# A change to a kernel

A Trainium2 kernel in raw Bass. Each change is traced through the code before it is run; then its result is given, and at the end why.

## The inputs

From the reference program:

~~~python
D_MODEL = 1024
BATCH = 1
SEQ = 256
DEPTH = 2
HEAD_DIM = 64
Q_BLOCK = 128
ROPE_THETA = 10000.0
NORM_EPS = 1e-6
A_HEADS = 8
A_KV_HEADS = 2
IDX_HEADS = 4
IDX_DIM = 64
DSA_TOPK = 256
B_HEADS = 8
B_KV_HEADS = 2
SWA_WINDOW = 128
C_HEADS = 8
C_KV_HEADS = 2
CMP_STRIDE = 16
CMP_LEN = 2 * CMP_STRIDE
CMP_HIDDEN = 128
SLC_BLOCK = 64
SLC_TOPN = 16
NSA_WINDOW = 512
D_HEADS = 8
Q_LORA = 256
KV_LORA = 128
NOPE_DIM = 64
ROPE_DIM = 32
V_DIM = 64
N_EVEN = (DEPTH + 1) // 2
N_ODD = DEPTH // 2
AB_SPLITS = (A_HEADS * HEAD_DIM, A_KV_HEADS * HEAD_DIM, A_KV_HEADS * HEAD_DIM, IDX_HEADS * IDX_DIM, IDX_DIM, IDX_HEADS, A_HEADS * HEAD_DIM, B_HEADS * HEAD_DIM, B_KV_HEADS * HEAD_DIM, B_KV_HEADS * HEAD_DIM, B_HEADS * HEAD_DIM)
AB_COLS = sum(AB_SPLITS)
AB_WIDTH = (A_HEADS + B_HEADS) * HEAD_DIM
CD_SPLITS = (C_HEADS * HEAD_DIM,) + (C_KV_HEADS * HEAD_DIM,) * 6 + (C_HEADS * 3, C_HEADS * HEAD_DIM, Q_LORA, KV_LORA, ROPE_DIM, D_HEADS * V_DIM)
DEPTH_2 = 1
N_MOD = 6
def setup_inputs(seed=0):
    out = dict(first_inputs(seed))
    for name, value in second_inputs(seed + 1).items():
        if name != "x":
            out[name + "_2"] = value
    return out
def setup_inputs(seed=0):
    import zlib
    import numpy as np
    out = dict(_drawn_inputs(seed))
    spreads = {}
    factors = {'a_qk_norm': 8.0,
     'a_kidx_norm': 3.982,
     'b_qk_norm': 8.0,
     'b_sinks': 64.0,
     'cd_norm': 4.69,
     'c_q_norm': 8.0,
     'c_k_norm': 8.0,
     'c_cmp_pe': 4.367,
     'd_q_lat_norm': 8.0,
     'd_kv_lat_norm': 7.853,
     'd_nope_norm': 8.0,
     'd_rope_norm': 8.0,
     'norm1_g_2': 40.739,
     'lambda_q1_2': 8.0,
     'lambda_k1_2': 8.0,
     'lambda_q2_2': 3.318,
     'lambda_k2_2': 8.0,
     'subln_g_2': 200.0,
     'pool_scale_2': 4.389,
     'norm2_g_2': 24.718,
     'b_router_group_2': 44.443,
     'b_router_expert_2': 48.363,
     'final_g_2': 25.505}
    for name, (base, spread) in spreads.items():
        noise = np.random.default_rng([zlib.crc32(name.encode()), seed]).standard_normal(out[name].shape)
        drawn = base * np.exp(spread * noise) if base else spread * noise
        out[name] = jnp.asarray(drawn.astype(out[name].dtype))
    for name, factor in factors.items():
        out[name] = (out[name] * factor).astype(out[name].dtype)
    return out
~~~

## The kernel

This version passes the check below. Parts that the changes do not touch are left out, as marked.

~~~python
import math
from contextlib import ExitStack
import numpy as np
import concourse.bass as bass
from concourse import mybir
P = 128
D = 1024
SEQ = 256
NT = SEQ // P
KD = D // P
HD = 64
NEG = -1.0e30
REMOVED = -3.0e38
EPS = 1e-6
TOPK_ROUNDS = min(256, SEQ // 4) // 8
N_CMP = SEQ // 16 - 1
# ... lines 17 to 41 left out
CONST_SIZES = [("ident", P), ("cos64", NT * 64), ("sin64", NT * 64), ("cos32", NT * 32), ("sin32", NT * 32),
# ... lines 43 to 54 left out
CO, CO_N = offsets(CONST_SIZES)
SM, SM_N = offsets(SMALL_SIZES)
UNITS = ([("B", g, t) for t in range(NT) for g in range(2)] + [("A", g, t) for t in range(NT) for g in range(2)],
         [("S", g, t) for t in range(NT) for g in range(2)] + [("W", g, t) for t in range(NT) for g in range(2)],
         [("D", g, t) for t in range(NT) for g in range(2)],
# ... lines 60 to 62 left out
def build(nc, x, ab_w, ab_out_w, cd_w, cmp_w1, cmp_w2, uq_w, ukv_w, cd_out_w, ada_w, ada_b, in_w, pool_mt, pool_w,
          router_w, out_w, norm_rows, gate_w, up_w, down_w, consts, smalls, out):
    F32, BF16, U8 = mybir.dt.float32, mybir.dt.bfloat16, mybir.dt.uint8
    ALU, ACT, AX = mybir.AluOpType, mybir.ActivationFunctionType, mybir.AxisListType
    ctx = ExitStack()
    with ctx:
        def sb(name, shape, dt=F32):
            return ctx.enter_context(nc.sbuf_tensor(name, shape, dt))
# ... lines 71 to 85 left out
        def upto(name, n):
            return sem(name), before_stage.get(name, 0) + n
        def sem(name):
            name = stage_of.get(name, name)
            if name not in made:
                made[name] = ctx.enter_context(nc.semaphore("s_" + name))
            return made[name]
        ring = [sb(f"ring{i}", [P, SLOT]) for i in range(SLOTS)]
        X = sb("X", [P, NT, D])
        hT = sb("hT", [P, KD, SEQ])
        Y = sb("Y", [P, NT, AB_N])
        MOD = sb("MOD", [P, 6, D])
        QT = sb("QT", [P, 16, SEQ])
        PB = sb("PB", [P, 2, 1024])
        PTB = sb("PTB", [P, 2, 2, 512])
        C = sb("C", [P, CO_N])
# ... lines 102 to 110 left out
        nmx = sb("nmx", [P, 24 * 4])
        sm = sb("sm", [P, 24 * 4])
        rc = sb("rc", [P, 24 * 4])
        sk = sb("sk", [P, 24 * 4])
        top8 = sb("top8", [P, 8])
# ... lines 116 to 123 stand in the diff
        share = sb("share", [P, P])
        RW = sb("RW", [P, KD, 36])
        cs = sb("cs", [P, 2, KD])
        WT = sb("WT", [P, NT, NE])
        banks = ctx.enter_context(nc.psum_tensor("banks", [P, 8, 512], F32))
        bank = [banks[:, i, :] for i in range(8)]
# ... lines 130 to 133 left out
        extra = sb("extra", [P, D])
        def const(name, rows=P):
            a, n = CO[name]
            return C[0:rows, a:a + n]
        def small(name, rows=P):
            a, n = SM[name]
            return SMB[0:rows, a:a + n]
        ident = const("ident")
        scrA = PB[:, :, :].rearrange("p a n -> p (a n)")
        scrB = PTB[:, :, :, :].rearrange("p a b n -> p (a b n)")
        Dq = hT[:, :, :].rearrange("p k n -> p (k n)")[:, 0:1536].rearrange("p (t n) -> p t n", t=NT)
# ... lines 145 to 150 stand in the diff
            return QT[:, 13:15, :] if c < 7 else hT[:, 6:8, :]
        qt_flat = QT[:, :, :].rearrange("p a n -> p (a n)")
        def part(a, n, k=1):
            return qt_flat[:, a:a + n].rearrange("p (k n) -> p k n", k=k)
        scratch = [(scrA, scrB), (qt_flat[:, 0:2048], qt_flat[:, 2048:4096])]
# ... lines 156 to 178 left out
        add_cols("about", ab_out_w, D)
        add_cols("cdin", cd_w, CD_N)
        chunks.append(("cmpw", [(0, SLOT, 32, cmp_w1)], ("cmp_hid", 1)))
        chunks.append(("lat", [(0, 1536, 2, rows(uq_w, 2)), (1536, 1024, 1, rows(ukv_w, 1)),
# ... lines 183 to 185 left out
        add_cols("cdout", cd_out_w, D)
        chunks.append(("rows", [(0, D, 1, norm_rows[:, 0:1]), (D, D, 1, norm_rows[:, 2:3])], ("final_row", 1)))
        add_cols("win", in_w, 2048)
        add_ada(10, 11)
        chunks.append(("pool", [(0, 2048, 8, pool_mt), (2048, 512, 4, pool_w), (2560, D, 1, norm_rows[:, 1:2])],
                       ("G_rows", 2)))
        add_ada(11, 12)
        add_cols("wout", out_w, D)
# ... lines 194 to 237 left out
        def gathered_weight(e, j):
            if (e, j) == (2, 2):
                return lambda c: (X[:, 0, :], X[:, 1, :], SMB[:, KD:KD + D], extra[:, :])[c]
            if (e, j) == (3, 0):
                return lambda k: hT[:, 2 * k:2 * k + 2, :].rearrange("p a n -> p (a n)") if k < 4 else \
                    Y[:, (k - 4) // 2, D + 512 * (k % 2):D + 512 * (k % 2) + 512]
# ... lines 244 to 258 left out
        def _(sp):
            def load_x(t):
                sp.dma_start(X[:, t, :], x[t * P:(t + 1) * P, :]).then_inc(sem(f"ld_x{t}"), 16)
            load_x(0)
            sp.dma_start(C[:, 0:P], consts[:, 0:P]).then_inc(sem("ld_id"), 16)
            sp.dma_start(SMB[:, 0:KD], smalls[:, 0:KD]).then_inc(sem("ld_col"), 16)
            load_x(1)
            for i, (name, parts, _) in enumerate(chunks):
                if name == "abin1":
                    sp.dma_start(C[:, P:CO_N], consts[:, P:CO_N]).then_inc(sem("ld_c"), 16)
# ... lines 269 to 272 left out
                for off, n, k, src in parts:
                    dst = ring[i % SLOTS][:, off:off + n].rearrange("p (k n) -> p k n", k=k)
                    sp.dma_start(dst, src).then_inc(sem(f"slot{i % SLOTS}"), 16)
# ... lines 276 to 303 left out
            sp.dma_start(mod_flat[:, D:5 * D].rearrange("p (k n) -> p k n", k=KD), srcs[1](2)).then_inc(sem("ahead1"), 16)
# ... lines 305 to 331 left out
            with sp.If(crowded == 0):
                gate3, down2 = srcs[0](3), srcs[2](2)
                sp.wait_ge(*upto("x_in", 2))
                sp.dma_start(X[:, :, :], down2[:, 0:2, :]).then_inc(sem("ahead2"), 16)
                sp.dma_start(SMB[:, KD:KD + D].unsqueeze(1), down2[:, 2:3, :]).then_inc(sem("ahead2"), 16)
                sp.dma_start(extra[:, :].unsqueeze(1), down2[:, 3:4, :]).then_inc(sem("ahead2"), 16)
# ... lines 338 to 351 left out
            for t in range(NT):
                sp.wait_ge(*upto("out", t + 1))
                sp.dma_start(out[t * P:(t + 1) * P, :], X[:, t, :]).then_inc(sem("st"), 16)
# ... lines 355 to 361 left out
        def _(pool):
            pool.memset(mhalf[:, :], -0.5).then_inc(sem("half"), 1)
            pool.wait_ge(*upto("half", 1))
            for n, (name, a, k) in enumerate(ROOTS):
                r = N_CMP if name == "kc" else P
                pool.wait_ge(*upto("ms", n + 1))
                pool.tensor_tensor(rs[0:r, a:a + k], st2[0:r, a:a + k], mhalf[0:r, a:a + k], ALU.pow)\
                    .then_inc(sem("root"), 1)
                if name in ("dh0", "dh1"):
# ... lines 371 to 374 left out
                    pool.tensor_tensor(q3, q3, small("gain_dq").unsqueeze(1).to_broadcast([P, 8, 96]), ALU.mult)\
                        .then_inc(sem("l_gain"), 1)
                    pool.tensor_tensor(k3[:, :, 0:64], k3[:, :, 0:64],
                                       small("gain_dk").unsqueeze(1).to_broadcast([P, 8, 64]), ALU.mult)\
                        .then_inc(sem("l_gain"), 1)
        @block.scalar
        def _(act):
            def sumsq(src, dst, name, scratch):
                act.activation(scratch, src, ACT.Square, accum_out=dst).then_inc(sem(name), 1)
            def turned_rows(tag, t, col=None):
                act.wait_ge(*upto(tag + "_T", 2 * t + 1))
                ts = slice(t * P, (t + 1) * P)
                if col is None:
                    act.activation(hT[:, 0:4, ts], bank[4 + 2 * t][:, :].rearrange("p (k n) -> p k n", k=4), ACT.Copy)\
# ... lines 389 to 391 left out
                for k in range(4):
                    ins = act.activation(hT[:, k, ts], bank[4 + 2 * t][:, k * P:(k + 1) * P], ACT.Copy,
                                         scale=SMB[:, a + k:a + k + 1])
                ins.then_inc(sem(tag + "_Ta"), 1)
            def evac_cols(tag, total, own=None):
                for c in range(-(-total // 512)):
                    n = min(512, total - 512 * c)
                    act.wait_ge(*upto(tag + "_mm", 2 * c + 1))
                    act.activation(Y[:, 0, 512 * c:512 * c + n], bank[(2 * c) % 4][:, 0:n], ACT.Copy)\
                       .then_inc(sem(tag + "_Pa"), 1)
                    if own is not None and c >= own:
                        act.wait_ge(*upto(tag + "_Pv", c))
                        act.wait_ge(*upto(tag + "_mm", 2 * c + 2))
                        act.activation(Y[:, 1, 512 * c:512 * c + n], bank[(2 * c + 1) % 4][:, 0:n], ACT.Copy)\
                           .then_inc(sem(tag + "_Pv"), 1)
                    yield c
            def squares_of_x(name, t):
                sumsq(X[:, t, :], st[:, t:t + 1], name + "_ss", Y[:, t, D:2 * D])
            exps = [0]
            def exp_unit(u):
# ... lines 412 to 416 left out
                scale = 96 ** -0.5 if kind == "D" else 0.125
# ... lines 418 to 423 left out
            def evac_PT(u):
# ... lines 425 to 428 left out
                act.activation(PTB[:, u % 2, 0:nb, :], banks[:, 4:4 + nb, :], ACT.Copy).then_inc(sem("ptA"), 1)
            def attention(part, ada=lambda u: None, after=lambda u: None):
# ... lines 431 to 433 left out
                for u in range(lo, hi):
                    evac_PT(u)
                    c = ada(u)
                    if c is not None:
                        act.wait_ge(*upto("ada_mm", c + 1))
                        act.activation(ada_part(c), bank[7][:, :], ACT.Copy).then_inc(sem("ada_p"), 1)
# ... lines 440 to 449 left out
            act.activation(cs[:, 1, :], small("c_col"), ACT.Silu).then_inc(sem("c_e"), 1)
# ... lines 451 to 455 left out
            for t in range(NT):
                act.wait_ge(*upto("abin_Pa" if t == 0 else "abin_Pv", 6))
                z = Y[:, t, AB["za"]:AB["za"] + 1024]
                act.activation(z, z, ACT.Silu).then_inc(sem("ab_z"), 1)
            for j in range(0, 7, 2):
                act.wait_ge(*upto("abq_T", j + 1))
                n = 2 if j < 6 else 1
                act.activation(QT[:, 2 * j:2 * j + n, :], bank[4 + j % 4][:, 0:256 * n], ACT.Copy)\
# ... lines 464 to 480 left out
            for t in range(NT):
                act.wait_ge(*upto("cdin_Pa" if t == 0 else "cdin_Pv", 6))
                z = Y[:, t, CD["zc"]:CD["zc"] + 1024]
                act.activation(z, z, ACT.Silu).then_inc(sem("cd_z"), 1)
            for j in range(0, 5, 2):
                act.wait_ge(*upto("cdq_T", j + 1))
                act.activation(QT[:, 2 * j:2 * j + (2 if j < 4 else 1), :], bank[4 + j % 4][:, 0:512 if j < 4 else 256],
                               ACT.Copy).then_inc(sem("cdq_Ta"), 1)
# ... lines 489 to 495 stand in the diff
                act.activation(Dk[:, 0, :].rearrange("p (h d) -> p h d", h=8)[:, 4 * half:4 * half + 4, 0:64],
                               b3[:, :, 0:64], ACT.Copy).then_inc(sem("d_a"), 1)
                act.activation(Dv[:, 0, 256 * half:256 * half + 256].rearrange("p (h d) -> p h d", h=4),
                               b3[:, :, 64:128], ACT.Copy).then_inc(sem("d_a"), 1)
            act.wait_ge(*upto("kc_raw", 1))
            act.activation(kcv[0:N_CMP, 2, :], kcv[0:N_CMP, 0, :], ACT.Square).then_inc(sem("kc_sq"), 1)
            act.wait_ge(*upto("uq_mm", 2))
            act.activation(Dq[:, 0, 0:512], bank[0][:, :], ACT.Copy).then_inc(sem("d_a"), 1)
            act.activation(Dq[:, 0, 512:768], bank[1][:, 0:256], ACT.Copy).then_inc(sem("d_a"), 1)
# ... lines 505 to 507 left out
                act.activation(gates[:, t, :], gates[:, t, :], ACT.Exp, scale=-1.0)\
                   .then_inc(sem("cd_ez"), 1)
            for t in range(NT):
                act.wait_ge(*upto("c_shift", t + 1))
# ... lines 512 to 521 stand in the diff
                act.activation(Dsq[:, t, 768:1280].rearrange("p (h d) -> p h d", h=8),
                               Dk[:, t, :].rearrange("p (h d) -> p h d", h=8)[:, :, 0:64], ACT.Square)\
                   .then_inc(sem("d_sq"), 1)
            act.wait_ge(*upto("c_done", 2))
            attention(1)
            for j in range(0, 8, 2):
                act.wait_ge(*upto("dq_T", j + 1))
                act.activation(QT[0:96, 2 * j:2 * j + 2, :], bank[4 + j % 4][0:96, :], ACT.Copy)\
# ... lines 530 to 541 left out
            for j in range(0, 4, 2):
                act.wait_ge(*upto("eq_T", j + 1))
                act.activation(QT[:, 2 * j:2 * j + 2, :], bank[4 + j % 4][:, :], ACT.Copy).then_inc(sem("eq_Ta"), 1)
# ... lines 545 to 561 left out
            def silu_gates(e, first=False):
                for c in range(FC):
# ... lines 564 to 566 left out
                    act.activation(sig[:, c, :], bank[c][:, 0:SEQ], ACT.Silu).then_inc(sem("hid_e"), 1)
            def take_tokens(q, half):
# ... lines 569 to 571 left out
                act.activation(XG[q % 2][:, 4 * half:4 * half + 4, :],
                               bank[0][:, :].rearrange("p (k n) -> p k n", k=4), ACT.Copy).then_inc(sem("g_xc"), 1)
            def gathered_silu(e):
# ... lines 575 to 577 left out
                act.activation(SIG, bank[1][0:64, 0:256], ACT.Silu).then_inc(sem("g_sig"), 1)
            def take_hidden(e):
# ... lines 580 to 582 left out
                act.activation(HG, bank[3][:, 0:128], ACT.Copy).then_inc(sem("g_hc"), 1)
# ... lines 584 to 587 left out
            with act.If(crowded == 0):
# ... lines 589 to 593 left out
                for b in range(4):
                    act.wait_ge(*upto("sums", b + 1))
                    sumsq(bank[4 + b][:, :], st[:, b:b + 1], "sum_ss", Y[:, b // 2, D + 512 * (b % 2):D + 512 * (b % 2) + 512])
# ... lines 597 to 604 left out
        def _(v):
            count = {}
            def go(ins, name):
                ins.then_inc(sem(name), 1)
                count[name] = count.get(name, 0) + 1
            def link(ins, name="dve"):
                go(ins, name)
                v.wait_ge(*upto(name, count[name]))
            roots = [0]
            def means(k, scale, rws=P, a=0, eps=EPS):
                go(v.tensor_scalar(st2[0:rws, a:a + k], st[0:rws, a:a + k], scale, eps, ALU.mult, ALU.add), "ms")
            def rooted():
                roots[0] += 1
                v.wait_ge(*upto("root", roots[0]))
            def root(k, scale, rws=P):
                means(k, scale, rws)
                rooted()
            def turned_rows(tag, t, col=None):
                v.wait_ge(*upto(tag + "_T", 2 * t + 2))
                dst = hT[:, 4:8, t * P:(t + 1) * P]
                src = bank[5 + 2 * t][:, :].rearrange("p (k n) -> p k n", k=4)
                if col is None:
                    go(v.tensor_copy(dst, src), tag + "_Tv")
                else:
                    a = SM[col][0]
                    go(v.tensor_tensor(dst, src, bc_dim(SMB[:, a + 4:a + 8], 4, P), ALU.mult), tag + "_Tv")
# ... lines 631 to 644 left out
            def add_x(tag, j, gate=None, scale=None):
# ... lines 646 to 648 left out
                src = bank[j % 4][:, :]
                if gate is not None:
                    link(v.tensor_tensor(tmp[:, :], src, MOD[:, gate, cols], ALU.mult))
                    src = tmp[:, :]
# ... lines 653 to 664 left out
            def heads(ap, n, d=HD):
                return ap.rearrange("p (h d) -> p h d", h=n)
            def bc_heads(ap, n, d=HD, rws=P):
                return ap.unsqueeze(1).to_broadcast([rws, n, d])
            def bc_dim(ap, n, d=HD, rws=P):
                return ap.unsqueeze(2).to_broadcast([rws, n, d])
# ... lines 671 to 707 left out
            def post(u):
                kind, g, t = ALL_UNITS[u]
                o = slice(4 * u, 4 * u + 4)
# ... lines 711 to 724 left out
                if kind == "E":
                    link(v.tensor_tensor(heads(tmp[:, :], 4, 128), heads(bank[6][:, :], 4, 128),
                                         bc_dim(rc[:, o], 4, 128), ALU.mult))
                    link(v.tensor_tensor(Y[:, t, 256 * g:256 * g + 256], tmp[:, 0:256], tmp[:, 256:512], ALU.add), "post")
                    return
                link(v.tensor_tensor(heads(tmp[:, 0:256], 4), heads(bank[6][:, 0:256], 4), bc_dim(rc[:, o], 4), ALU.mult))
                if kind == "D":
                    z = Y[:, t, CD["zd"] + 256 * g:CD["zd"] + 256 * g + 256]
                    link(v.tensor_tensor(z, z, tmp[:, 0:256], ALU.mult), "post")
                    return
                got = tmp[:, 0:256].rearrange("p (g n) -> p g n", g=2)
# ... lines 736 to 762 left out
            def ada_rows(u):
                c = ada_during(u)
                if c is not None:
                    ada(c)
                    if c == 10:
                        arrived(v, "pool")
                        link(v.scalar_tensor_tensor(out=MOD[:, 4, :], in0=MOD[:, 4, :], scalar=1.0,
                                                    in1=weights("pool")[:, 2560:2560 + D], op0=ALU.add, op1=ALU.mult),
                             "G_rows")
            def latent_sums(t):
                v.wait_ge(*upto("d_sq", 2 * t + 2))
                sq = Dsq[:, t, 0:768].rearrange("p (h d) -> p h d", h=8)
                go(v.tensor_reduce(st[:, 0:8], sq[:, :, 0:64], AX.X, ALU.add), "dve")
                link(v.tensor_reduce(st[:, 8:16], sq[:, :, 64:96], AX.X, ALU.add))
                go(v.tensor_reduce(st[:, 16:24], heads(Dsq[:, t, 768:1280], 8), AX.X, ALU.add), "dve")
                link(v.tensor_scalar(st[:, 8:16], st[:, 8:16], 2.0, None, ALU.mult))
                means(24, 1.0 / HD)
            def latent_norm(t):
                q3, k3 = heads(Dq[:, t, :], 8), heads(Dk[:, t, :], 8)
                rooted()
                go(v.tensor_tensor(q3[:, :, 0:64], q3[:, :, 0:64], bc_dim(rs[:, 0:8], 8), ALU.mult), "dve")
                go(v.tensor_tensor(q3[:, :, 64:96], q3[:, :, 64:96], bc_dim(rs[:, 8:16], 8, 32), ALU.mult), "dve")
                v.wait_ge(*upto("dve", count["dve"]))
                link(v.tensor_tensor(k3[:, :, 0:64], k3[:, :, 0:64], bc_dim(rs[:, 16:24], 8), ALU.mult), "l_norm")
            def latent_rope(t):
                q3, k3 = heads(Dq[:, t, :], 8), heads(Dk[:, t, :], 8)
                go(v.tensor_copy(k3[:, :, 64:96], bc_heads(Y[:, t, CD["kr"]:CD["kr"] + 32], 8, 32)), "dve")
                v.wait_ge(*upto("l_gain", 2 * t + 2))
                rope(q3[:, :, 64:96], 8, tab("cos32", t, 32), tab("sin32", t, 32), 32,
                     heads(Drope[0], 8), heads(Drope[1], 8), "d_scr")
# ... lines 793 to 796 left out
            def heads_normed(t):
                v.wait_ge(*upto("esub_sq", t + 1))
                o = slice(4 * t, 4 * t + 4)
                link(v.tensor_reduce(st[:, o], heads(Y[:, t, 2048:2560], 4, 128), AX.X, ALU.add))
                means(4, 1.0 / 128, a=4 * t)
                rooted()
                link(v.tensor_scalar(rs[:, o], rs[:, o], 1.0 - LAMBDA_INIT, None, ALU.mult))
                z = heads(Y[:, t, 0:512], 4, 128)
                link(v.tensor_tensor(z, z, bc_dim(rs[:, o], 4, 128), ALU.mult))
                link(v.tensor_tensor(z, z, bc_heads(small("subln"), 4, 128), ALU.mult), "esub")
# ... lines 807 to 812 left out
            for t in range(NT):
                turned_rows("abx", t, "ab_col")
            v.wait_ge(*upto("ld_s", 16))
            v.wait_ge(*upto("ld_id", 16))
            v.wait_ge(*upto("ld_c", 16))
# ... lines 818 to 823 stand in the diff
            evac_cols("abin", AB_N, range(3))
            for t in range(NT):
                v.wait_ge(*upto("ab_sq", t + 1))
                link(v.tensor_reduce(st[:, 21 * t:21 * t + 21], heads(scratch[t][0][:, 0:1344], 21), AX.X, ALU.add))
                means(21, 1.0 / HD, a=21 * t)
            for t in range(NT):
                rooted()
                v.wait_ge(*upto("abin_Pa" if t == 0 else "abin_Pv", 4))
                z = heads(Y[:, t, 0:1344], 21)
                link(v.tensor_tensor(z, z, bc_dim(rs[:, 21 * t:21 * t + 21], 21), ALU.mult))
                gain_heads(Y[:, t, 0:1344], "gain_ab", (8, 8, 2, 2, 1))
                rope(heads(Y[:, t, 0:1600], 25), 25, tab("cos64", t, 64), tab("sin64", t, 64), 64,
                     *(heads(a[:, 0:1600], 25) for a in scratch[t]), "ab_scr")
# ... lines 837 to 839 left out
            for t in range(NT):
                go(v.tensor_copy(tmp[:, P * t:P * t + P].rearrange("p (a d) -> p a d", a=2),
                                 Y[:, t, AB["ki"]:AB["ki"] + 64].unsqueeze(1).to_broadcast([P, 2, 64])), "ki2")
            for j in range(1, 7, 2):
                v.wait_ge(*upto("abq_T", j + 1))
                go(v.tensor_copy(QT[:, 2 * j:2 * j + 2, :], bank[4 + j % 4][:, :]), "abq_Tv")
# ... lines 846 to 851 left out
            def index_sum(t):
                K, wi, work = P * (t + 1), Y[:, t, AB["wi"]:AB["wi"] + 4], index_scores(t)
                v.wait_ge(*upto("idx_r", 2 * t + 2))
                for h in range(4):
                    src = index_relu(t, h % 2)[:, h // 2, :]
                    if h == 0:
                        link(v.tensor_scalar(work, src, wi[:, 0:1], None, ALU.mult))
                    else:
                        link(v.scalar_tensor_tensor(out=work, in0=src, scalar=wi[:, h:h + 1], in1=work, op0=ALU.mult, op1=ALU.add))
# ... lines 861 to 880 left out
            for t in range(NT):
                v.wait_ge(*upto("cd_sq", t + 1))
                sq, s0 = scratch[t][0], st[:, 15 * t:15 * t + 15]
                go(v.tensor_reduce(s0[:, 0:12], heads(sq[:, 0:768], 12), AX.X, ALU.add), "dve")
                go(v.tensor_reduce(s0[:, 12:13], sq[:, 768:800], AX.X, ALU.add), "dve")
                go(v.tensor_reduce(s0[:, 13:14], sq[:, 800:1056], AX.X, ALU.add), "dve")
                link(v.tensor_reduce(s0[:, 14:15], sq[:, 1056:1184], AX.X, ALU.add))
# ... lines 888 to 890 left out
                means(15, 1.0 / HD, a=15 * t)
            for t in range(NT):
                rooted()
                r0 = rs[:, 15 * t:15 * t + 15]
                z = heads(Y[:, t, 0:768], 12)
                link(v.tensor_tensor(z, z, bc_dim(r0[:, 0:12], 12), ALU.mult))
# ... lines 897 to 904 left out
                rope(kr.unsqueeze(1), 1, tab("cos32", t, 32), tab("sin32", t, 32), 32,
                     *(a[:, 0:32].unsqueeze(1) for a in scratch[t]), None)
                rope(z, 12, tab("cos64", t, 64), tab("sin64", t, 64), 64,
                     *(heads(a[:, 0:768], 12) for a in scratch[t]), "cd_scr")
            for j in range(1, 6, 2):
                v.wait_ge(*upto("cdq_T", j + 1))
                if j < 5:
                    go(v.tensor_copy(QT[:, 2 * j:2 * j + 2, :], bank[4 + j % 4][:, :]), "cdq_Tv")
                else:
                    a = SM["qlat_col"][0]
                    for k in range(2):
                        go(v.tensor_scalar(QT[:, 10 + k, :], bank[5][:, 256 * k:256 * k + 256], SMB[:, a + k:a + k + 1],
# ... lines 917 to 919 left out
            link(v.tensor_scalar(QT[:, 8, :], QT[:, 8, :], SMB[:, a:a + 1], None, ALU.mult), "kvlat")
            pe = small("pe")
            cin = QT[:, 6:8, :].rearrange("p g (n l) -> p g n l", l=16)
            cmp_x = [scrB[:, 1024 * half:1024 * half + 512].rearrange("p (g n l) -> p g n l", g=2, l=16)
                     for half in range(2)]
            go(v.memset(cmp_x[1][:, :, 15, :], 0.0), "cmp_in")
            for half in range(2):
                for g in range(2):
                    n = 16 - half
# ... lines 929 to 947 stand in the diff
            for half in range(2):
                v.wait_ge(*upto("ukv_mm", half + 3))
                b3 = bank[6 + half][:, :].rearrange("p (h d) -> p h d", h=4)
                go(v.tensor_copy(heads(Dk[:, 1, :], 8)[:, 4 * half:4 * half + 4, 0:64], b3[:, :, 0:64]), "d_v")
                go(v.tensor_copy(heads(Dv[:, 1, 256 * half:256 * half + 256], 4), b3[:, :, 64:128]), "d_v")
# ... lines 953 to 956 left out
                v.wait_ge(*upto("cd_z", t + 1))
                link(v.tensor_scalar(gates[:, t, :], gates[:, t, :], 1.0, None, ALU.add))
                link(v.reciprocal(gates[:, t, :], gates[:, t, :]))
            cm = CO["cmpmask"][0]
            for t in range(NT):
# ... lines 962 to 971 stand in the diff
                link(v.tensor_tensor(pc[:, :, 0:N_CMP], pc[:, :, 0:N_CMP], bc_dim(s0[:, 0:8], 8, N_CMP), ALU.subtract), "c_shift")
                v.wait_ge(*upto("c_exp", t + 1))
                link(v.tensor_reduce(s0[:, 8:16], pc[:, :, 0:N_CMP], AX.X, ALU.add))
                link(v.tensor_scalar(s0[:, 8:16], s0[:, 8:16], 1e-30, None, ALU.max))
                link(v.reciprocal(s0[:, 16:24], s0[:, 8:16]))
                link(v.tensor_tensor(s0[:, 16:24], s0[:, 16:24],
                                     gates[:, t, :].rearrange("p (h j) -> p h j", j=3)[:, :, 0], ALU.mult))
            for t in range(NT):
                v.wait_ge(*upto("c_pv", t + 1))
                link(v.tensor_tensor(heads(Y[:, t, 0:512], 8), heads(bank[6 + t][:, :], 8), bc_dim(st[:, 24 * t + 16:24 * t + 24], 8), ALU.mult), "c_done")
            attention(1, latents_during)
            for j in range(1, 8, 2):
                v.wait_ge(*upto("dq_T", j + 1))
                go(v.tensor_copy(QT[0:96, 2 * j:2 * j + 2, :], bank[4 + j % 4][0:96, :]), "dq_Tv")
# ... lines 986 to 989 left out
            for i in range(2):
                link(v.tensor_tensor_reduce(tmp[:, 0:64], SMB[:, a + 128 * i:a + 128 * i + 64],
# ... lines 992 to 997 left out
            link(v.scalar_tensor_tensor(out=MOD[:, 1, :], in0=MOD[:, 1, :], scalar=1.0, in1=weights("rows")[:, 0:D],
                                        op0=ALU.add, op1=ALU.mult), "G_rows")
            add_and_norm("cdout", "e1", "e1x", rows_=(1, 0))
            link(v.tensor_scalar(MOD[:, 0, :], weights("rows")[:, D:2 * D], math.sqrt(D), None, ALU.mult), "final_row")
            evac_cols("win", 2048, range(2))
            for t in range(NT):
                v.wait_ge(*upto("win_Pa" if t == 0 else "win_Pv", 2))
                rope(heads(Y[:, t, 0:1024], 16)[:, :, 0:16], 16, tab("cosE", t, 16), tab("sinE", t, 16), 16,
                     heads(scrA[:, 0:256], 16), heads(scrB[:, 0:256], 16), "e_rope")
                v.wait_ge(*upto("e_rope", t + 1))
            evac_cols("win", 2048, (2, 3))
            for j in range(1, 4, 2):
                v.wait_ge(*upto("eq_T", j + 1))
                go(v.tensor_copy(QT[:, 2 * j:2 * j + 2, :], bank[4 + j % 4][:, :]), "eq_Tv")
            for g in range(4):
                v.wait_ge(*upto("pool_d", g + 1))
                go(v.tensor_copy(QT[:, 8 + g, :], bank[g][:, 0:SEQ]), "pool_dv")
# ... lines 1015 to 1025 left out
            def each(ap, n):
                return ap.unsqueeze(2).to_broadcast([P, NT, n])
            def first_best(vals, n, hot, sc):
                link(v.tensor_reduce(st[:, 0:2], vals, AX.X, ALU.max))
                link(v.tensor_tensor(sc, vals, each(st[:, 0:2], n), ALU.is_equal))
                link(v.tensor_tensor(sc, sc, rank[:, 0:n].unsqueeze(1).to_broadcast([P, NT, n]), ALU.mult))
                link(v.tensor_reduce(st[:, 2:4], sc, AX.X, ALU.max))
# ... lines 1033 to 1040 left out
            link(v.tensor_tensor(masked, masked, ghot.unsqueeze(3).to_broadcast([P, NT, 4, 8]), ALU.mult))
            link(v.tensor_reduce(el, masked.rearrange("p t g e -> p t e g"), AX.X, ALU.add))
# ... lines 1043 to 1047 left out
            def by_group(out, vals):
                return v.tensor_tensor(out[:, :, :].rearrange("p t (g e) -> p t g e", g=4),
                                       vals.unsqueeze(2).to_broadcast([P, NT, 4, 8]),
                                       ghot.unsqueeze(3).to_broadcast([P, NT, 4, 8]), ALU.mult)
# ... lines 1052 to 1056 left out
            link(v.tensor_reduce(st[:, 4:6], hot2, AX.X, ALU.add))
# ... lines 1058 to 1062 left out
            def add_experts(t):
                v.wait_ge(*upto("gated", 2 * t + 2))
                v.tensor_tensor(X[:, t, :], X[:, t, :], yacc[t], ALU.add).then_inc(sem("res"), 1)
# ... lines 1066 to 1080 left out
            def quad(a, q):
                return a[:, :, 4 * q:4 * q + 4].unsqueeze(3).to_broadcast([P, NT, 4, CAP])
# ... lines 1083 to 1162 left out
        def _(pe):
# ... lines 1164 to 1249 left out
            def finish_unit(u, hi, c):
# ... lines 1251 to 1256 left out
                for kb in range(nb):
                    for h in range(4):
                        ins = pe.transpose(bank[4 + kb][:, h * P:(h + 1) * P],
                                           PB[:, u % 2, h * K + kb * P:h * K + kb * P + P], ident)
# ... lines 1261 to 1306 left out
            kinds = [pair(AB["qa0"], j) for j in range(4)] + [pair(AB["qb0"], j) for j in range(4)] + \
                [tr(AB["ka"]), tr(AB["kb"]), tr(AB["qi"]), tr(AB["qi"] + 128), [tmp[:, P * t:P * t + P] for t in range(NT)]]
# ... lines 1309 to 1314 left out
            for t in range(NT):
                K = P * (t + 1)
                for h in range(4):
                    r = slice(64 * (h % 2), 64 * (h % 2) + 64)
                    ins = pe.matmul(bank[2 * t + h % 2][:, (h // 2) * SEQ:(h // 2) * SEQ + K],
                                    QT[r, 10 + h // 2, t * P:(t + 1) * P], QT[r, 12, 0:K], start=True, stop=True)
# ... lines 1321 to 1329 left out
            project("about", D, first_outputs)
# ... lines 1331 to 1342 left out
            cin = [scrB[:, 1024 * half:1024 * half + 512].rearrange("p (n l) -> p n l", l=16) for half in range(2)]
            for l in range(0, 32, 2):
                half = l // 16
                for odd in range(2):
                    for i in range(2):
                        r, o = slice(64 * i, 64 * i + 64), 64 * i + 32 * odd
# ... lines 1349 to 1351 left out
            arrived(pe, "lat")
            lat = weights("lat")
            for t in range(NT):
                for half in range(2):
                    pe.matmul(bank[4 + 2 * t + half][:, :], QT[:, 8, t * P:(t + 1) * P],
                              lat[:, 1536 + 512 * half:2048 + 512 * half], start=True, stop=True)\
                      .then_inc(sem("ukv_mm"), 1)
            pe.wait_ge(*upto("cmp_c", 1))
# ... lines 1360 to 1371 stand in the diff
                    for k in range(2):
                        ins = pe.matmul(bank[b][:, 0:cols.stop - cols.start], QT[:, 10 + k, t * P:(t + 1) * P],
                                        uq[:, k, cols], start=(k == 0), stop=(k == 1))
# ... lines 1375 to 1407 stand in the diff
            pe.wait_ge(*upto("d_scr", 2))
            transposes("dq", [sum(heads96[2 * i:2 * i + 2], []) for i in range(8)],
                       lambda j: pe.wait_ge(*upto("post", U0[2])) if j == 2 else None)
            pe.wait_ge(*upto("dq_Ta", 4))
            pe.wait_ge(*upto("dq_Tv", 4))
# ... lines 1413 to 1416 left out
            project("cdout", D, second_outputs)
# ... lines 1418 to 1434 left out
            for t in range(NT):
                for g in range(4):
                    ins = pe.matmul(bank[6 + t][:, 128 * g:128 * g + 128], QT[:, 8 + g, t * P:(t + 1) * P],
# ... lines 1438 to 1445 left out
            project("wout", D, third_outputs)
            rows_ready = normed_rows("moe", "mx")
            for t in range(NT):
# ... lines 1449 to 1455 left out
                for c in range(2):
                    ins = pe.matmul(bank[4 + 2 * t + c][:, :], ident, X[:, t, 512 * c:512 * c + 512], start=True, stop=False)
# ... lines 1458 to 1488 left out
            def gather(q, half):
# ... lines 1490 to 1494 left out
                for k in range(4):
                    for t in range(NT):
                        ins = pe.matmul(bank[0][:, P * k:P * k + P], Y[:, t, 4 * half + k:D:KD], SEL[:, t, :],
# ... lines 1498 to 1672 left out
~~~

## The check

Each version is built for the chip and then run in the instruction-level simulator with its race detector on. The run must end, and the outputs must be finite and agree with the reference within bounds. A version can fail by a data race, a semaphore race, a deadlock, NaN or inf, wrong values, a read of memory that it has not written, or a refusal by the build. The simulator fills memory that was never written with NaN and refuses most reads of bytes that still belong to an earlier tile. The race detector takes semaphore waits and drains, with what follows from them, as order. Queue order serves between TensorE's matmuls and transposes, except in the row-tile case below; on another engine it does not order a compute instruction's write after an earlier compute instruction's read, whatever the distance. It also counts as data races, when nothing orders them, two engines on one PSUM bank and 32-partition quadrant, reads included; two matmuls from different row tiles of one tiling mode into one bank and quadrant; and two Pool instructions in which different Q7 cores both read or both write the same 16 partitions, the cores being counted from each operand's start partition. A wait on an engine's compute instruction covers its earlier compute instructions. Most reads of SBUF or PSUM bytes last written under another tensor's name are refused, padding included.

## Change 1, to the kernel above

~~~diff
--- before.py
+++ after.py
@@ -116,8 +116,9 @@
         tmp = sb("tmp", [P, 512])
         gates = sb("gates", [P, NT, 24])
         kcv = sb("kcv", [P, 3, 128])
-        kcT = sb("kcT", [P, 16])
-        hcT = sb("hcT", [P, 64])
+        kcT = sb("kcT", [P, 2, 16])
+        own_head = sb("own_head", [P, 8])
+        hcT = sb("hcT", [P, 160])
         lam = sb("lam", [P, 8])
         rt = sb("rt", [P, NT, 5, 36])
         silu_c = sb("silu_c", [P, KD, 32])
@@ -145,6 +146,7 @@
         mod_flat = MOD[:, :, :].rearrange("p a n -> p (a n)")
         Dk = mod_flat[:, 3584:5120].rearrange("p (t n) -> p t n", t=NT)
         Dv = mod_flat[:, 5120:6144].rearrange("p (t n) -> p t n", t=NT)
+        vc_own = scrB[:, 512:1024]
         yacc = [Y[:, t, D:2 * D] for t in range(NT)]
         hid, sig = [QT[:, 4 * i:4 * i + 4, :] for i in range(2)]
         def ada_part(c):
@@ -489,7 +491,10 @@
             act.wait_ge(*upto("cmp_hid", 1))
             act.activation(tmp[:, 0:128], bank[0][:, 0:128], ACT.Copy).then_inc(sem("cmp_c"), 1)
             act.wait_ge(*upto("cmp_t", 1))
-            act.activation(hcT[:, :], bank[1][:, 0:64], ACT.Silu).then_inc(sem("cmp_h"), 1)
+            act.activation(hcT[:, 0:32], bank[1][:, 0:32], ACT.Silu).then_inc(sem("cmp_h"), 1)
+            act.activation(hcT[:, 32:160].rearrange("p (g r n) -> p g r n", g=2, r=4),
+                           bank[1][:, 32:64].rearrange("p (g n) -> p g n", g=2).unsqueeze(2).to_broadcast([P, 2, 4, 16]),
+                           ACT.Silu).then_inc(sem("cmp_h"), 1)
             for half in range(2):
                 act.wait_ge(*upto("ukv_mm", half + 1))
                 b3 = bank[4 + half][:, :].rearrange("p (h d) -> p h d", h=4)
@@ -512,10 +517,8 @@
                 act.activation(scrA[:, 128 * t:128 * t + 128], scrA[:, 128 * t:128 * t + 128], ACT.Exp, scale=0.125)\
                    .then_inc(sem("c_exp"), 1)
             for t in range(NT):
-                for half in range(2):
-                    act.wait_ge(*upto("c_T", 2 * t + half + 1))
-                    act.activation(scrB[0:N_CMP, 1024 * t + 512 * half:1024 * t + 512 * half + 512],
-                                   bank[4 + half][0:N_CMP, :], ACT.Copy).then_inc(sem("c_Ta"), 1)
+                act.wait_ge(*upto("c_T", t + 1))
+                act.activation(scrB[:, P * t:P * t + P], bank[4 + t][:, 0:P], ACT.Copy).then_inc(sem("c_Ta"), 1)
             act.wait_ge(*upto("d_v", 6))
             for t in range(NT):
                 act.activation(Dsq[:, t, 0:768], Dq[:, t, :], ACT.Square).then_inc(sem("d_sq"), 1)
@@ -818,6 +821,8 @@
             go(v.tensor_copy(identb[:, :], ident), "masks")
             go(v.tensor_copy(bandcaus[:, P:2 * P], const("causal")), "masks")
             go(v.tensor_copy(bandcaus[:, 0:P], const("band")), "masks")
+            go(v.tensor_reduce(own_head[:, :], ident.rearrange("p (h n) -> p h n", n=16), AX.X, ALU.add), "own_head")
+            go(v.memset(kcT[:, :, :], 0.0), "own_head")
             v.wait_ge(*upto("c_e", 1))
             go(v.tensor_copy(silu_c[:, :, :], cs[:, 1, :].unsqueeze(2).to_broadcast([P, KD, 32])), "silu_c")
             go(v.memset(share[:, :], 1 / 32), "silu_c")
@@ -929,19 +934,25 @@
                     go(v.tensor_tensor(cmp_x[half][:, g, 0:n, :], cin[:, g, half:16, :],
                                        pe[:, 16 * half:16 * half + 16].unsqueeze(1).to_broadcast([P, n, 16]), ALU.add),
                        "cmp_in")
+            v.wait_ge(*upto("own_head", 2))
             v.wait_ge(*upto("cmp_out", 1))
             go(v.tensor_copy(kcv[0:N_CMP, 0, :], bank[2][0:N_CMP, 0:128]), "kc_raw")
-            go(v.tensor_copy(kcv[0:N_CMP, 1, :], bank[2][0:N_CMP, 128:256]), "vc")
             v.wait_ge(*upto("kc_sq", 1))
             kc3 = heads(kcv[0:N_CMP, 0, :], 2)
             link(v.tensor_reduce(st[0:N_CMP, 0:2], heads(kcv[0:N_CMP, 2, :], 2), AX.X, ALU.add))
-            root(2, 1.0 / HD, N_CMP)
+            means(2, 1.0 / HD, N_CMP)
+            v.wait_ge(*upto("vc_rep", 1))
+            go(v.tensor_tensor(heads(vc_own, 8), bc_heads(bank[3][:, 384:448], 8), bc_dim(own_head[:, :], 8), ALU.mult),
+               "vc_own")
+            rooted()
             link(v.tensor_tensor(kc3, kc3, bc_dim(rs[0:N_CMP, 0:2], 2, 64, N_CMP), ALU.mult))
             link(v.tensor_tensor(kc3, kc3, bc_heads(small("gain_kc", N_CMP), 2, 64, N_CMP), ALU.mult))
             rope(kc3, 2, const("ccos", N_CMP), const("csin", N_CMP), 64, heads(tmp[0:N_CMP, 0:128], 2),
                  heads(tmp[0:N_CMP, 128:256], 2), "kc", N_CMP)
             v.wait_ge(*upto("kc_T", 1))
-            go(v.tensor_copy(kcT[:, 0:N_CMP], bank[3][:, 0:N_CMP]), "kcT")
+            for g in range(2):
+                r = slice(64 * g, 64 * g + 64)
+                go(v.tensor_copy(kcT[r, g, 0:N_CMP], bank[3][r, 256:256 + N_CMP]), "kcT")
             v.wait_ge(*upto("uq_mm", 4))
             go(v.tensor_copy(Dq[:, 1, 0:512], bank[2][:, :]), "d_v")
             go(v.tensor_copy(Dq[:, 1, 512:768], bank[3][:, 0:256]), "d_v")
@@ -962,10 +973,10 @@
                 s0 = st[:, 24 * t:24 * t + 24]
                 v.wait_ge(*upto("c_score", t + 1))
                 pc = scrA[:, 128 * t:128 * t + 128].rearrange("p (h n) -> p h n", h=8)
-                for g in range(2):
-                    src = bank[2 * t + g][:, 0:64].rearrange("p (h n) -> p h n", h=4)
-                    link(v.tensor_tensor(pc[:, 4 * g:4 * g + 4, 0:N_CMP], src[:, :, 0:N_CMP],
-                                         bc_heads(C[:, cm + 16 * t:cm + 16 * t + N_CMP], 4, N_CMP), ALU.add))
+                late = C[:, cm + 16 * t:cm + 16 * t + N_CMP].unsqueeze(1).unsqueeze(1).to_broadcast([P, 2, 4, N_CMP])
+                link(v.tensor_tensor(pc[:, :, 0:N_CMP].rearrange("p (g r) n -> p g r n", g=2),
+                                     bank[t][:, 0:128].rearrange("p (r g n) -> p g r n", r=4, g=2)[:, :, :, 0:N_CMP],
+                                     late, ALU.add))
                 link(v.tensor_reduce(s0[:, 0:8], pc[:, :, 0:N_CMP], AX.X, ALU.max))
                 link(v.tensor_scalar(s0[:, 0:8], s0[:, 0:8], NEG * 1e-10, None, ALU.max))
                 link(v.memset(pc[:, :, N_CMP:16], NEG))
@@ -1360,12 +1371,13 @@
             ins = pe.matmul(bank[1][:, 0:64], tmp[:, 0:128], const("fold"), start=True, stop=True)
             ins.then_inc(sem("cmp_t"), 1)
             pe.wait_ge(*upto("cmp_h", 1))
-            for i in range(2):
-                for g in range(2):
-                    ins = pe.matmul(bank[2][0:N_CMP, 128 * i + 64 * g:128 * i + 64 * g + 64],
-                                    hcT[:, 32 * i + 16 * g:32 * i + 16 * g + N_CMP], lat[:, 2560 + 64 * i:2624 + 64 * i],
-                                    start=True, stop=True)
+            for g in range(2):
+                ins = pe.matmul(bank[2][0:N_CMP, 64 * g:64 * g + 64], hcT[:, 16 * g:16 * g + N_CMP], lat[:, 2560:2624],
+                                start=True, stop=True)
             ins.then_inc(sem("cmp_out"), 1)
+            pe.wait_ge(*upto("cmp_h", 2))
+            pe.matmul(bank[3][:, 384:448], hcT[:, 32:160], lat[:, 2624:2688], start=True, stop=True)\
+              .then_inc(sem("vc_rep"), 1)
             uq = lat[:, 0:1536].rearrange("p (k n) -> p k n", k=2)
             def latent_queries(t):
                 for b, cols in ((2 * t, slice(0, 512)), (2 * t + 1, slice(512, 768))):
@@ -1375,33 +1387,26 @@
                     ins.then_inc(sem("uq_mm"), 1)
             latent_queries(0)
             pe.wait_ge(*upto("kc", 1))
-            pe.transpose(bank[3][:, 0:N_CMP], kcv[0:N_CMP, 0, :], ident[0:N_CMP, 0:N_CMP]).then_inc(sem("kc_T"), 1)
-            pe.wait_ge(*upto("kcT", 1))
-            pe.wait_ge(*upto("vc", 1))
+            pe.transpose(bank[3][:, 256:256 + N_CMP], kcv[0:N_CMP, 0, :], ident[0:N_CMP, 0:N_CMP])\
+              .then_inc(sem("kc_T"), 1)
+            pe.wait_ge(*upto("kcT", 2))
             latent_queries(1)
             pe.wait_ge(*upto("d_a", 6))
             pe.wait_ge(*upto("d_v", 6))
-            for t in range(NT):
-                for g in range(2):
-                    r = slice(64 * g, 64 * g + 64)
-                    for h in range(4):
-                        ins = pe.matmul(bank[2 * t + g][:, 16 * h:16 * h + N_CMP], QT[r, h, t * P:(t + 1) * P],
-                                        kcT[r, 0:N_CMP], start=True, stop=True)
+            pe.wait_ge(*upto("kcT", 2))
+            for t in range(NT):
+                for r in range(4):
+                    ins = pe.matmul(bank[t][:, 32 * r:32 * r + 32], QT[:, r, t * P:(t + 1) * P],
+                                    kcT[:, :, :].rearrange("p g n -> p (g n)"), start=True, stop=True)
                 ins.then_inc(sem("c_score"), 1)
+            pe.wait_ge(*upto("vc_own", 1))
             for t in range(NT):
                 pe.wait_ge(*upto("c_exp", t + 1))
-                if t == 1:
-                    pe.wait_ge(*upto("c_Ta", 2))
-                for half in range(2):
-                    for h in range(4):
-                        a = P * t + 64 * half + 16 * h
-                        ins = pe.transpose(bank[4 + half][0:N_CMP, h * P:(h + 1) * P], scrA[:, a:a + N_CMP], ident)
-                    ins.then_inc(sem("c_T"), 1)
-                pe.wait_ge(*upto("c_Ta", 2 * t + 2))
-                for h in range(8):
-                    ins = pe.matmul(bank[6 + t][:, 64 * h:64 * h + 64], scrB[0:N_CMP, D * t + P * h:D * t + P * h + P],
-                                    kcv[0:N_CMP, 1, 64 * (h // 4):64 * (h // 4) + 64], start=True, stop=True)
-                ins.then_inc(sem("c_pv"), 1)
+                pe.transpose(bank[4 + t][:, 0:P], scrA[:, P * t:P * t + P], ident).then_inc(sem("c_T"), 1)
+            for t in range(NT):
+                pe.wait_ge(*upto("c_Ta", t + 1))
+                pe.matmul(bank[6 + t][:, :], scrB[:, P * t:P * t + P], vc_own, start=True, stop=True)\
+                  .then_inc(sem("c_pv"), 1)
             pe.wait_ge(*upto("c_done", 2))
             attention(1)
             heads96 = [[src[:, t, 96 * h:96 * h + 96] for t in range(NT)] for src in (Dq, Dk) for h in range(8)]
~~~

### Trace

1. Hunks in order.
 - Tensors: `kcT` grows to [P, 2, 16], `own_head` [P, 8] is new, `hcT` grows to [P, 160].
 - `vc_own` names `scrB[:, 512:1024]`, which is part of PTB.
 - ScalarE: two Silu writes into `hcT`, so `cmp_h` now reaches 2. `c_Ta` becomes one copy per t, from bank 4+t to `scrB[:, 128t:128t+128]`.
 - VectorE start: `own_head` reduce and `kcT` memset, with semaphore `own_head` reaching 2.
 - VectorE compressed keys: the `vc` copy goes, `vc_own` is formed from bank 3 columns 384:448, and `kcT` is filled in two copies.
 - VectorE scores: one add per t, from bank t.
 - TensorE: `cmp_out` from two matmuls, new `vc_rep` in bank 3, `kc_T` moved to bank 3 columns 256:271, scores in banks 0 and 1, one transpose and one PV matmul per t.

2. `hcT` layout. Bank 1 holds columns 32i+16g+n. The second Silu reads 32:64 as (g, n), broadcasts over r=4, and writes 32+64g+16r+n. With h=4g+r that is 32+16h+n: the first column is 32 (h=0, n=0), a middle one is 32+64=96 (h=4), the last is 159. The shapes [P,2,4,16] agree on both sides. ScalarE may read PSUM at fp32 and write SBUF. Column n=15 comes from `cmp_x[1][:, :, 15, :]`, set to 0.0, and the written block 15 of `cmp_x[0]`, so it is finite.

3. Does TensorE use `hcT` or bank 1 too early? `cmp_out` waits `cmp_h` 1 and reads columns 0:32 while ScalarE writes 32:160, which are disjoint bytes. It writes bank 2 while ScalarE reads bank 1. `vc_rep` waits `cmp_h` 2, and `latent_queries(0)`, which overwrites bank 1, stands after that wait. Closed.

4. Bank 3 is now written earlier than before, by `vc_rep`. Could an old reader still be in it? Its last printed use is the cdin projection: chunk c puts t=1 in bank (2c+1)%4, so bank 3 for c=1, 3, 5. The width is 512+768+24+512+256+128+32+512=2744, six chunks. ScalarE waits `cdin_Pv` 6 before `cd_z`, well ahead of `cmp_h` on the same engine, and TensorE waits `cmp_h`. The evacuation is ordered before `vc_rep`.

5. Bank 3 afterwards. VectorE waits `vc_rep` 1 and reads columns 384:448. The next TensorE write to the bank is the `kc` transpose, behind `upto("kc", 1)`. `kc` is raised by the rope, after `vc_own` on VectorE, and a wait covers earlier instructions of that engine. Next come two `kcT` copies, `upto("kcT", 2)`, then `latent_queries(1)` in banks 2 and 3. Bank 2's reader, `kc_raw`, precedes `kc`. The removed `vc` wait guarded only the removed copy. The Trainium skill's PSUM page says a start matmul clears bits over the whole bank; each bank 3 group finishes before the next begins, so no partial sum is lost.

6. `kcT` values. The memset is followed by `v.wait_ge(*upto("own_head", 2))` before the two copies, so the write after write is ordered. Copy g=0 takes partitions 0:64 to `kcT[0:64, 0, 0:15]`; g=1 takes 64:128 to `kcT[64:128, 1, 0:15]`. Source and destination partitions match, and everything else is zero. TensorE waits `kcT` 2, so all 32 columns have been written before the read.

7. Score numbers. The old loop contracted `QT[r, h]` with group g on partitions 64g. The new one contracts all 128 partitions with a block-diagonal right side, so column 32r+16g+n is head 4g+r against key n. For r=0 the columns are 0:32, for r=2 they are 64:96, for r=3 they are 96:128. The reader splits (r g n), orders it g r n, and writes `pc` split as (g r), hence h=4g+r. The `late` mask broadcasts over g and r. One PSUM input and one SBUF input are legal on VectorE. `c_score` rises once per t.

8. Bank use in scores. Banks 0 and 1 were read by ScalarE into `Dq[:, 0]`; TensorE waits `d_a` 6 (four from the two ukv halves, two from these copies). While VectorE reads bank 0 for t=0, TensorE writes bank 1. No bank is shared.

9. Transposing the full 128 columns now includes n=15 of each head. `link(v.memset(pc[:, :, N_CMP:16], NEG))` writes it before `c_shift`; the exp of -1e30 times 0.125 is 0. So the extra rows are finite zeros, multiplying finite value rows.

10. `vc_own` numbers. `own_head[p, h]` sums `ident` over columns 16h to 16h+15, so it is 1 where p//16 = h; VectorE has waited `ld_id`. `vc_rep` row 16h+n holds the compressed value n for group h//4. The product keeps it only in columns 64h to 64h+63. The PV matmul contracts the 128 (h, n) rows into 512 columns, exactly one bank and the same order that `heads(bank[6 + t], 8)` reads. The numbers match the old loop.

11. Who else holds `scrB[:, 512:1024]`? `cmp_x` occupies 0:512 and 1024:1536. The cd rope for t=0 reached column 767 on VectorE, and the later `kvlat` link covers its accesses. The earlier PTB readers are attention matmuls, whose results `post` consumed on VectorE. The ScalarE copies take 0:256, after its wait on `cmp_hid`, so `cmp_x` has been read. TensorE waits `vc_own` 1. Attention's next PTB writes follow `c_done` 2, hence both PV matmuls. Closed.

12. Can the waits cycle? VectorE: `cmp_out`, `kc_raw`, `kc_sq`, `means`, `vc_rep`, `vc_own`, `rooted`. ScalarE raises `cmp_h` before waiting `kc_raw`; TensorE reaches `vc_rep` from `cmp_h` 2 alone. Pool needs only `ms`. Later, TensorE performs both transposes before PV; ScalarE performs both exps before `c_Ta` and needs only `c_T`. VectorE gets `c_exp` 1 without `c_Ta`. No cycle.

13. Banks 4 and 5 for `c_T`: their ukv reads are in `d_a` 6. TensorE writes bank 5 while ScalarE reads bank 4. Banks 6 and 7 are guarded by `d_v` 6 (two plus four). While VectorE reads bank 6, TensorE writes bank 7. Closed.

14. Left out: the tables behind `stage_of` and `before_stage`, the release of chunk `lat`, and any other wait on `vc`, `c_T` or `c_Ta`, whose counts changed. The printed users of these names are all updated, and `vc_rep` reads `lat` before the last `uq_mm`. SBUF growth is 16+8+96 floats, 480 bytes per partition; the full total cannot be formed.

15. No fault was found in printed lines. The riskiest new access is `vc_rep` with its read in bank 3, closed by `upto("cmp_h", 2)` before the write and `upto("kc", 1)` after the read. The forecast is a pass, with the unseen semaphore tables the main remaining doubt.

Verdict before the run: it passes the check (chance of passing: 86 in 100).

### Result

The version passed the check. It also gave the right result on a Trainium2 chip.

## Why change 1 passed

A near version failed with a data race:

~~~text
PsumBankConflict: PSUM bank conflict (core 0): DVE READ(banks) and the earlier PE WRITE(banks) both use PSUM bank 3, partitions 0-31, and nothing orders them: the earlier instruction is PE instruction #616 and engine DVE is only synchronized with PE instructions through #612.
Prior Instruction I-3508 :  PE Matmult out=[dt.float32@banks_set+1536:[[4096, 128], [1, 256]]] in=[dt.float32@ring4_set+1280:[[4096, 128], [1, 256]], dt.float32@QT_set+2944:[[4096, 128], [1, 128]]] start_tensor_calc=False stop_tensor_calc=True tile_size=(128, 128) tile_position=(0, 0)  update:S[s_uq_mm]++1
[cut]
~~~

From that version to this one:

~~~diff
--- before.py
+++ after.py
@@ -147,4 +147,5 @@
         Dk = mod_flat[:, 3584:5120].rearrange("p (t n) -> p t n", t=NT)
         Dv = mod_flat[:, 5120:6144].rearrange("p (t n) -> p t n", t=NT)
+        vc_own = scrB[:, 512:1024]
         yacc = [Y[:, t, D:2 * D] for t in range(NT)]
         hid, sig = [QT[:, 4 * i:4 * i + 4, :] for i in range(2)]
@@ -940,5 +941,9 @@
             kc3 = heads(kcv[0:N_CMP, 0, :], 2)
             link(v.tensor_reduce(st[0:N_CMP, 0:2], heads(kcv[0:N_CMP, 2, :], 2), AX.X, ALU.add))
-            root(2, 1.0 / HD, N_CMP)
+            means(2, 1.0 / HD, N_CMP)
+            v.wait_ge(*upto("vc_rep", 1))
+            go(v.tensor_tensor(heads(vc_own, 8), bc_heads(bank[3][:, 384:448], 8), bc_dim(own_head[:, :], 8), ALU.mult),
+               "vc_own")
+            rooted()
             link(v.tensor_tensor(kc3, kc3, bc_dim(rs[0:N_CMP, 0:2], 2, 64, N_CMP), ALU.mult))
             link(v.tensor_tensor(kc3, kc3, bc_heads(small("gain_kc", N_CMP), 2, 64, N_CMP), ALU.mult))
@@ -949,7 +954,4 @@
                 r = slice(64 * g, 64 * g + 64)
                 go(v.tensor_copy(kcT[r, g, 0:N_CMP], bank[3][r, 256:256 + N_CMP]), "kcT")
-            v.wait_ge(*upto("vc_rep", 1))
-            go(v.tensor_tensor(heads(tmp[:, :], 8), bc_heads(bank[3][:, 384:448], 8), bc_dim(own_head[:, :], 8), ALU.mult),
-               "vc_own")
             v.wait_ge(*upto("uq_mm", 4))
             go(v.tensor_copy(Dq[:, 1, 0:512], bank[2][:, :]), "d_v")
@@ -1388,5 +1390,5 @@
             pe.transpose(bank[3][:, 256:256 + N_CMP], kcv[0:N_CMP, 0, :], ident[0:N_CMP, 0:N_CMP])\
               .then_inc(sem("kc_T"), 1)
-            pe.wait_ge(*upto("kc_raw", 1))
+            pe.wait_ge(*upto("kcT", 2))
             latent_queries(1)
             pe.wait_ge(*upto("d_a", 6))
@@ -1404,5 +1406,5 @@
             for t in range(NT):
                 pe.wait_ge(*upto("c_Ta", t + 1))
-                pe.matmul(bank[6 + t][:, :], scrB[:, P * t:P * t + P], tmp[:, :], start=True, stop=True)\
+                pe.matmul(bank[6 + t][:, :], scrB[:, P * t:P * t + P], vc_own, start=True, stop=True)\
                   .then_inc(sem("c_pv"), 1)
             pe.wait_ge(*upto("c_done", 2))
~~~

Bank 3 could most easily have broken. It holds `vc_rep` in columns 384:448, the key transpose in 256:271 and then `latent_queries(1)` in 0:256. The columns are disjoint, but the check's stated rule, and the Trainium skill's PSUM page, go by bank and 32-partition quadrant.

In this version VectorE reads 384:448 for `vc_own` before the rope and the two `kcT` copies. TensorE then issues `pe.wait_ge(*upto("kcT", 2))` before `latent_queries(1)`. A wait covers the engine's earlier instructions, so all three bank 3 reads have finished.

Between the key transpose and `latent_queries(1)` the near version waited only for `kc_raw`, a copy out of bank 2, and it formed `vc_own` after the `kcT` copies. Its message names a PE write at `banks_set+1536`, which is 3 × 512, 256 columns wide, raising `s_uq_mm`: the bank 3 matmul of `latent_queries(1)`. DVE was synchronized only through #612, likely the key transpose, because four latent matmuls follow it and end at #616.

The DVE read is not named; it is likely a `kcT` copy or the `vc_own` read. Changing the wait alone would leave the late `vc_own` read uncovered (not run), so the move matters too. The kernel before the change waited on `kcT` 1, which covered its only `kcT` copy.

The trace in hindsight. The forecast was right. Step 5 decided it: it lists the bank 3 reads and quotes `upto("kcT", 2)` before `latent_queries(1)`. The recounts hold: 2744 columns in six chunks, `d_a` 6 as four plus two, `d_v` 6 as two plus four, and 16+8+96 floats as 480 bytes. Step 15 ranked the `vc_rep` read riskiest and closed it with `kc`; the near run shows that the later wait on `kcT` carries the rest of the bank. Step 14 left open the semaphore tables, the release of chunk `lat` and the space total; the pass settles these for this build and simulator run. Step 4 rested on the last printed use of bank 3.

To carry over. When several results are packed into one PSUM bank, list every read of that bank on other engines and check that the wait before the next matmul into it covers the last of them, even where the columns are disjoint.
